# Deeper weight staging in the latent front end, a look-ahead in the norm-and-transpose stage, and result stores moved into the MLP stage

A Trainium2 kernel in raw Bass, reviewed for correctness before it was run.

## The reference

~~~python
import math
import jax, jax.numpy as jnp
from jax import lax
import numpy as np
D_MODEL = 1024
BATCH = 1
SEQ = 1024
DEPTH = 1
DEC_BATCH = 8
DEC_SEQ = 8
PAST_LEN = 4096
PAGE_SIZE = 128
N_META = 16
N_HEADS = 8
QK_NOPE = 64
QK_ROPE = 32
QK_HEAD = QK_NOPE + QK_ROPE
V_HEAD = D_MODEL // N_HEADS
Q_LORA = 3 * D_MODEL // 8
KV_LORA = D_MODEL // 4
POOL_WIDTH = D_MODEL // 2
POOL_WINDOWS = (2, 4, 8, 16)
POOL_GROUPS = len(POOL_WINDOWS)
POOL_GROUP_WIDTH = POOL_WIDTH // POOL_GROUPS
POOL_GROUP_OUT = D_MODEL // POOL_GROUPS
POOL_STATE = max(POOL_WINDOWS) - 1
D_FF = 4 * D_MODEL
ROPE_BASE = 10000.0
EPS = 1e-6
Q_BLOCK = 128
SCALE = QK_HEAD ** -0.5
IN_WIDTHS = (POOL_WIDTH, Q_LORA, KV_LORA, QK_ROPE, 2 * D_MODEL)
D_IN = sum(IN_WIDTHS)
IN_SPLITS = tuple(int(s) for s in np.cumsum(IN_WIDTHS)[:-1])
kernel_name = "hybrid_pool_mla_decoder_step"
def rms_norm(x, g):
    xf = x.astype(jnp.float32)
    y = xf * lax.rsqrt(jnp.mean(xf * xf, axis=-1, keepdims=True) + EPS)
    return (y * g.astype(jnp.float32)).astype(x.dtype)
def head_gain(g_nope, g_rope_pair):
    return jnp.concatenate([g_nope, g_rope_pair, g_rope_pair])
def rope_tables(pos):
    inv = ROPE_BASE ** (-jnp.arange(0, QK_ROPE, 2, dtype=jnp.float32) / QK_ROPE)
    ang = pos.astype(jnp.float32)[:, None] * inv[None, :]
    cos = jnp.concatenate([jnp.cos(ang), jnp.cos(ang)], axis=-1)
    sin = jnp.concatenate([jnp.sin(ang), jnp.sin(ang)], axis=-1)
    return cos, sin
def apply_rope(x, cos, sin):
    xf = x.astype(jnp.float32)
    x1, x2 = xf[..., :QK_ROPE // 2], xf[..., QK_ROPE // 2:]
    rot = jnp.concatenate([-x2, x1], axis=-1)
    return (xf * cos + rot * sin).astype(x.dtype)
def mixer_inputs(xn, pos, w_in, g_q_lat, w_uq, g_kv_lat, g_qn_nope, g_qn_rope):
    proj = xn @ w_in
    u_pool, q_lat, c_kv, k_r, gate_logits = jnp.split(proj, IN_SPLITS, axis=-1)
    cos, sin = rope_tables(pos)
    q = rms_norm(q_lat, g_q_lat) @ w_uq
    q = q.reshape(*xn.shape[:-1], N_HEADS, QK_HEAD)
    q = jnp.concatenate([q[..., :QK_NOPE], apply_rope(q[..., QK_NOPE:], cos[:, None, :], sin[:, None, :])], axis=-1)
    q = rms_norm(q, head_gain(g_qn_nope, g_qn_rope))
    c_kv = rms_norm(c_kv, g_kv_lat)
    k_r = apply_rope(k_r, cos, sin)
    return u_pool, q, c_kv, k_r, gate_logits
def mla_keys(c_kv, k_r, w_uk, g_kn_nope, g_kn_rope):
    k_nope = jnp.einsum('...tr,rhd->...thd', c_kv, w_uk)
    k_rope = jnp.broadcast_to(k_r[..., None, :], k_nope.shape[:-1] + (QK_ROPE,))
    k = jnp.concatenate([k_nope, k_rope], axis=-1)
    return rms_norm(k, head_gain(g_kn_nope, g_kn_rope))
def prompt_attention(q, c_kv, k_r, w_uk, w_uv, g_kn_nope, g_kn_rope):
    B, T = q.shape[0], q.shape[1]
    k = mla_keys(c_kv, k_r, w_uk, g_kn_nope, g_kn_rope)
    v = jnp.einsum('btr,rhv->bthv', c_kv, w_uv)
    n_blk = -(-T // Q_BLOCK)
    pad = n_blk * Q_BLOCK - T
    qb = jnp.pad(q, ((0, 0), (0, pad), (0, 0), (0, 0)))
    qb = qb.reshape(B, n_blk, Q_BLOCK, N_HEADS, QK_HEAD).transpose(1, 0, 2, 3, 4)
    k_pos = jnp.arange(T)
    def block(args):
        qi, blk = args
        q_pos = blk * Q_BLOCK + jnp.arange(Q_BLOCK)
        s = jnp.einsum('bqhd,bkhd->bhqk', qi, k, preferred_element_type=jnp.float32) * SCALE
        s = jnp.where(k_pos[None, :] <= q_pos[:, None], s, -jnp.inf)
        p = jax.nn.softmax(s, axis=-1).astype(v.dtype)
        return jnp.einsum('bhqk,bkhv->bqhv', p, v)
    o = lax.map(block, (qb, jnp.arange(n_blk)))
    o = o.transpose(1, 0, 2, 3, 4).reshape(B, n_blk * Q_BLOCK, N_HEADS * V_HEAD)
    return o[:, :T]
def sample_attention(q, c_new, kr_new, cache_kv_latent, cache_k_rope, page_table,
                     w_uk, w_uv, g_kn_nope, g_kn_rope):
    past = page_table.shape[1] * PAGE_SIZE
    S = q.shape[1]
    k_pos = jnp.arange(past + S)
    q_pos = past + jnp.arange(S)
    mask = k_pos[None, :] <= q_pos[:, None]
    def one_seq(args):
        pt, qi, ci, kri = args
        c_all = jnp.concatenate([cache_kv_latent[pt].reshape(past, KV_LORA).astype(ci.dtype), ci], axis=0)
        kr_all = jnp.concatenate([cache_k_rope[pt].reshape(past, QK_ROPE).astype(kri.dtype), kri], axis=0)
        k = mla_keys(c_all, kr_all, w_uk, g_kn_nope, g_kn_rope)
        s = jnp.einsum('qhd,khd->hqk', qi, k, preferred_element_type=jnp.float32) * SCALE
        s = jnp.where(mask[None], s, -jnp.inf)
        p = jax.nn.softmax(s, axis=-1).astype(c_all.dtype)
        ctx = jnp.einsum('hqk,kr->qhr', p, c_all)
        return jnp.einsum('qhr,rhv->qhv', ctx, w_uv).reshape(S, N_HEADS * V_HEAD)
    return lax.map(one_seq, (page_table, q, c_new, kr_new))
def pool_mixer(u, prefix, pos, w_pool_map, pool_scale):
    B, T = u.shape[0], u.shape[1]
    full = jnp.concatenate([prefix, u], axis=1).astype(jnp.float32)
    cs = jnp.concatenate([jnp.zeros((B, 1, POOL_WIDTH), jnp.float32), jnp.cumsum(full, axis=1)], axis=1)
    start = POOL_STATE + 1
    means = []
    for g, w in enumerate(POOL_WINDOWS):
        c0, c1 = g * POOL_GROUP_WIDTH, (g + 1) * POOL_GROUP_WIDTH
        win = cs[:, start:start + T, c0:c1] - cs[:, start - w:start - w + T, c0:c1]
        cnt = jnp.minimum(w, pos + 1).astype(jnp.float32)[None, :, None]
        means.append(win / cnt)
    d = (jnp.concatenate(means, axis=-1) - u.astype(jnp.float32)).astype(u.dtype)
    d = d.reshape(B, T, POOL_GROUPS, POOL_GROUP_WIDTH)
    out = jnp.einsum('btgc,gcd->btgd', d, w_pool_map).reshape(B, T, D_MODEL)
    return out * pool_scale
def merge_and_mlp(x, pool_out, attn_out, gate_logits, w_o, g_mlp, w_ff1, w_ff2):
    g = jax.nn.sigmoid(gate_logits.astype(jnp.float32)).astype(x.dtype)
    g_pool, g_att = g[..., :D_MODEL], g[..., D_MODEL:]
    h = x + (g_pool * pool_out + g_att * attn_out) @ w_o
    z = jax.nn.relu(rms_norm(h, g_mlp) @ w_ff1)
    return h + (z * z) @ w_ff2
def setup_inputs(seed: int = 0) -> dict:
    key = jax.random.key(seed)
    ks = jax.random.split(key, 26)
    n_pages = PAST_LEN // PAGE_SIZE
    n_used = DEC_BATCH * n_pages
    n_phys = n_used + n_used // 4
    f32 = jnp.float32
    def nrm(k, shape, scale):
        return jax.random.normal(k, shape, f32) * scale
    def gain(k, n):
        return 1.0 + 0.1 * jax.random.normal(k, (n,), f32)
    page_table = jax.random.permutation(ks[5], n_phys)[:n_used].reshape(DEC_BATCH, n_pages).astype(jnp.int32)
    return {
        "x_prompt": nrm(ks[0], (BATCH, SEQ, D_MODEL), 1.0),
        "x_sample": nrm(ks[1], (DEC_BATCH, DEC_SEQ, D_MODEL), 1.0),
        "cache_kv_latent": nrm(ks[2], (n_phys, PAGE_SIZE, KV_LORA), 1.0),
        "cache_k_rope": nrm(ks[3], (n_phys, PAGE_SIZE, QK_ROPE), 1.0),
        "state_pool": nrm(ks[4], (DEC_BATCH, POOL_STATE, POOL_WIDTH), 1.0),
        "page_table": page_table,
        "meta_tokens": nrm(ks[6], (N_META, D_MODEL), 1.0),
        "g_attn": gain(ks[7], D_MODEL),
        "w_in": nrm(ks[8], (D_MODEL, D_IN), D_MODEL ** -0.5),
        "g_q_lat": gain(ks[9], Q_LORA),
        "w_uq": nrm(ks[10], (Q_LORA, N_HEADS * QK_HEAD), Q_LORA ** -0.5),
        "g_kv_lat": gain(ks[11], KV_LORA),
        "g_qn_nope": gain(ks[12], QK_NOPE),
        "g_qn_rope": gain(ks[13], QK_ROPE // 2),
        "w_uk": nrm(ks[14], (KV_LORA, N_HEADS, QK_NOPE), KV_LORA ** -0.5),
        "g_kn_nope": gain(ks[15], QK_NOPE),
        "g_kn_rope": gain(ks[16], QK_ROPE // 2),
        "w_uv": nrm(ks[17], (KV_LORA, N_HEADS, V_HEAD), KV_LORA ** -0.5),
        "w_pool_map": nrm(ks[18], (POOL_GROUPS, POOL_GROUP_WIDTH, POOL_GROUP_OUT), POOL_GROUP_WIDTH ** -0.5),
        "pool_scale": gain(ks[19], D_MODEL),
        "w_o": nrm(ks[20], (D_MODEL, D_MODEL), D_MODEL ** -0.5),
        "g_mlp": gain(ks[21], D_MODEL),
        "w_ff1": nrm(ks[22], (D_MODEL, D_FF), D_MODEL ** -0.5),
        "w_ff2": nrm(ks[23], (D_FF, D_MODEL), D_FF ** -0.5),
    }
def reference(x_prompt, x_sample, cache_kv_latent, cache_k_rope, state_pool, page_table,
              meta_tokens, g_attn, w_in, g_q_lat, w_uq, g_kv_lat, g_qn_nope, g_qn_rope,
              w_uk, g_kn_nope, g_kn_rope, w_uv, w_pool_map, pool_scale, w_o, g_mlp, w_ff1, w_ff2):
    B = x_prompt.shape[0]
    meta = jnp.broadcast_to(meta_tokens.astype(x_prompt.dtype)[None], (B, N_META, D_MODEL))
    xp = jnp.concatenate([meta, x_prompt], axis=1)
    T = xp.shape[1]
    pos_p = jnp.arange(T)
    xn_p = rms_norm(xp, g_attn)
    u_p, q_p, c_p, kr_p, gl_p = mixer_inputs(xn_p, pos_p, w_in, g_q_lat, w_uq, g_kv_lat, g_qn_nope, g_qn_rope)
    pool_p = pool_mixer(u_p, jnp.zeros((B, POOL_STATE, POOL_WIDTH), u_p.dtype), pos_p, w_pool_map, pool_scale)
    att_p = prompt_attention(q_p, c_p, kr_p, w_uk, w_uv, g_kn_nope, g_kn_rope)
    y_full = merge_and_mlp(xp, pool_p, att_p, gl_p, w_o, g_mlp, w_ff1, w_ff2)
    y_prompt = y_full[:, N_META:]
    pool_state_prompt = u_p[:, T - POOL_STATE:]
    past = page_table.shape[1] * PAGE_SIZE
    S = x_sample.shape[1]
    pos_s = past + jnp.arange(S)
    xn_s = rms_norm(x_sample, g_attn)
    u_s, q_s, c_s, kr_s, gl_s = mixer_inputs(xn_s, pos_s, w_in, g_q_lat, w_uq, g_kv_lat, g_qn_nope, g_qn_rope)
    prefix = state_pool.astype(u_s.dtype)
    pool_s = pool_mixer(u_s, prefix, pos_s, w_pool_map, pool_scale)
    att_s = sample_attention(q_s, c_s, kr_s, cache_kv_latent, cache_k_rope, page_table,
                             w_uk, w_uv, g_kn_nope, g_kn_rope)
    y_sample = merge_and_mlp(x_sample, pool_s, att_s, gl_s, w_o, g_mlp, w_ff1, w_ff2)
    pool_state_sample = jnp.concatenate([prefix, u_s], axis=1)[:, -POOL_STATE:]
    return (y_prompt, y_sample, c_p, kr_p, pool_state_prompt, c_s, kr_s, pool_state_sample)
_drawn_inputs = setup_inputs
def setup_inputs(seed=0):
    import zlib
    import numpy as np
    out = dict(_drawn_inputs(seed))
    spreads = {}
    factors = {'cache_kv_latent': 4.093,
     'cache_k_rope': 7.526,
     'g_q_lat': 8.0,
     'g_qn_nope': 8.0,
     'g_qn_rope': 8.0,
     'g_kn_nope': 8.0,
     'g_kn_rope': 8.0}
    for name, (base, spread) in spreads.items():
        noise = np.random.default_rng([zlib.crc32(name.encode()), seed]).standard_normal(out[name].shape)
        drawn = base * np.exp(spread * noise) if base else spread * noise
        out[name] = __import__('jax').numpy.asarray(drawn.astype(out[name].dtype))
    for name, factor in factors.items():
        out[name] = (out[name] * factor).astype(out[name].dtype)
    return out
~~~

## The kernel before

This version passed the check below.

Parts that the change does not touch are left out, as marked.

~~~python
from contextlib import ExitStack
import numpy as np
import concourse.bass as bass
from concourse import mybir
from concourse.alu_op_type import AluOpType as ALU
ACT = mybir.ActivationFunctionType
F32 = mybir.dt.float32
F32R = mybir.dt.float32r
I32 = mybir.dt.int32
AX = mybir.AxisListType
RMAX = bass.bass_isa.ReduceOp.max
P = 128
D = 1024
KD = D // P
SEQ = 1024
META = 16
TP = SEQ + META
NSEQ = 8
NNEW = 8
TS = NSEQ * NNEW
H = 8
NOPE = 64
ROPE = 32
QK = NOPE + ROPE
QL = 384
KV = 256
LAT = QL + KV + ROPE
POOL = 512
VH = 128
FF = 4096
PAST = 4096
PAGE = 128
NPAGE = PAST // PAGE
GP = 4
NG = NSEQ * NPAGE // GP
GS = NPAGE // GP
RING = 2 * GS
LAG = GS + 3
WINDOWS = (2, 4, 8, 16)
STATE = 15
SCALE = float(QK) ** -0.5
EPS = 1e-6
NEG = -1e30
TOK = SEQ + TS
TOKM = TOK + META
INNER_ROPE_TILES = 10
# ... lines 47 to 56 left out
def allocator(nc, ctx):
    def sb(name, shape, dt=F32):
        return ctx.enter_context(nc.sbuf_tensor(name, list(shape), dt))
    def sem(name):
        return nc.alloc_semaphore(name)
# ... lines 62 to 75 left out
def load_constants(nc, A, C):
    with ExitStack() as ctx:
# ... lines 78 to 83 left out
        def _(sp):
# ... lines 85 to 88 left out
            sp.dma_start(C["pages"][:], A["page_table"].rearrange("(a b) n -> a (b n)", a=1)).then_inc(const_in, 16)
            for k, (nope, rope) in enumerate((("g_qn_nope", "g_qn_rope"), ("g_kn_nope", "g_kn_rope"))):
                sp.dma_start(gq[0:NOPE, k:k + 1], col(A[nope])).then_inc(const_in, 16)
                for half in range(2):
# ... lines 93 to 101 left out
                                    base=0, pattern=[[-1, P]], channel_multiplier=1)
        @block.vector
        def _(dve):
            dve.wait_ge(const_in, 16 * 15)
            nc.vector.tensor_tensor(C["gqk"][:], gq[:, 0:1], gq[:, 1:2], ALU.mult)
            nc.vector.tensor_tensor(C["gqk_rope"][:], C["gr"][:, 0:1], C["gr"][:, 1:2], ALU.mult)
def front(nc, A, C, ps, tag, tiles, wlh, wll, w_uq, w_uk, cT, qT, kT, qk, ckr):
    N = len(tiles)
    NP = min(2, N)
    with ExitStack() as ctx:
        sb, sem = stage_allocator(nc, ctx)
        n = lambda s: f"{tag}_{s}"
        x = sb(n("x"), [P, NP, D])
        xn = sb(n("xn"), [P, D])
        junk = sb(n("junk"), [P, D])
        hsq = sb(n("hsq"), [P, 2 * H * QK])
        xTh = sb(n("xTh"), [P, KD, P], F32R)
        xTl = sb(n("xTl"), [P, KD, P], F32R)
        lat = sb(n("lat"), [P, LAT])
        qln = sb(n("qln"), [P, QL])
        rt = sb(n("rt"), [P, 2, H, ROPE])
        krt = sb(n("krt"), [P, 2, ROPE])
        qlT = sb(n("qlT"), [P, 3, P])
        st = sb(n("st"), [P, N, 96])
        wraw = sb(n("wraw"), [P, 2, LAT])
        x_in = [sem(n(f"x_in{i}")) for i in range(2)]
        w_in = [sem(n(f"w_in{i}")) for i in range(2)]
        uq_in = sem(n("uq_in"))
        wh_done, wl_done = sem(n("wh_done")), sem(n("wl_done"))
        out_done = [sem(n(f"out{i}")) for i in range(2)]
        names = ("ssx", "vx", "sx", "rx", "xnd", "xtp", "xth", "xtl", "latp", "latc", "ss2", "v2", "s2", "r2",
                 "latn", "ropek", "ctp", "qltc", "ctc", "qkp", "qkc", "ropet", "roped", "sq", "ssh", "vh", "sh",
                 "rh", "norm", "qtp", "ktp", "qtc", "ktc")
        s = {k: sem(n(k)) for k in names}
        block = ctx.enter_context(nc.Block())
        w_lat = A["w_in"][:, POOL:POOL + LAT].rearrange("(k p) n -> p k n", p=P)
        has_q = [t[4] is not None for t in tiles]
        with_q = lambda i: sum(has_q[:max(i, 0)])
# ... lines 140 to 142 left out
        def four(ap, r):
            return ap.rearrange("p (a b) -> p a b", b=P)[:, :, 0:r]
        @block.sync
        def _(sp):
            for i, (src, r, *_rest) in enumerate(tiles):
                wait_past(sp, s["xnd"], i - 1)
                sp.dma_start(x[0:r, i % 2, :], src).then_inc(x_in[i % 2], 16)
                if i == 0:
                    for k in range(KD):
                        wait_past(sp, wl_done, k - 1)
                        sp.dma_start(wraw[:, k % 2, :], w_lat[:, k, :]).then_inc(w_in[k % 2], 16)
                    sp.dma_start(w_uq[:], A["w_uq"].rearrange("(k p) n -> p k n", p=P)).then_inc(uq_in, 16)
                    sp.dma_start(w_uk[:], A["w_uk"].rearrange("(k p) h d -> p k (h d)", p=P)).then_inc(uq_in, 16)
        @block.gpsimd
        def _(pool):
            for i, (_s, r, _t, _c, _q, c_out, kr_out) in enumerate(tiles):
                pool.wait_ge(s["ropek"], i + 1)
                pool.dma_start(c_out, ckr[0:r, i % 2, 0:KV]).then_inc(out_done[i % 2], 16)
                pool.dma_start(kr_out, ckr[0:r, i % 2, KV:KV + ROPE]).then_inc(out_done[i % 2], 16)
            for j in range(2):
# ... lines 163 to 165 left out
        def _(act):
            for g in range(-1, N + 2):
# ... lines 168 to 179 left out
                if i < N:
                    r = tiles[i][1]
                    act.wait_ge(x_in[i % 2], 16 * (i // 2 + 1))
                    wait_past(act, s["ss2"], 2 * (i - 1))
                    nc.scalar.activation(junk[0:r, :], x[0:r, i % 2, :], ACT.Square,
                                         accum_out=st[0:r, i, 0:1]).then_inc(s["ssx"], 1)
                    act.wait_ge(s["vx"], i + 1)
                    nc.scalar.activation(st[0:r, i, 2:3], st[0:r, i, 1:2], ACT.Sqrt).then_inc(s["sx"], 1)
                    if i == 0:
                        for k in range(KD):
                            act.wait_ge(w_in[k % 2], 16 * (k // 2 + 1))
                            nc.scalar.activation(wlh[:, k, :], wraw[:, k % 2, :], ACT.Copy).then_inc(wh_done, 1)
                i = g - 2
                if 0 <= i < N:
                    r, par = tiles[i][1], i % NP
                    act.wait_ge(s["qkc"], 3 * i + 3)
                    act.wait_ge(s["roped"], 2 * i + 2)
                    wait_past(act, s["ssh"], i)
                    nc.scalar.activation(hsq[0:r, :], qk[0:r, par].rearrange("p a h d -> p (a h d)"),
                                         ACT.Square).then_inc(s["sq"], 1)
                    act.wait_ge(s["vh"], i + 1)
                    nc.scalar.activation(st[0:r, i, 48:64], st[0:r, i, 32:48], ACT.Sqrt).then_inc(s["sh"], 1)
                i = g
                if 0 <= i < N:
# ... lines 204 to 206 left out
                    nc.scalar.activation(lat[0:r, 0:QL], ps[0:r, 2, 0:QL], ACT.Copy).then_inc(s["latc"], 1)
                    nc.scalar.activation(lat[0:r, QL:LAT], ps[0:r, 3, 0:LAT - QL], ACT.Copy).then_inc(s["latc"], 1)
                    act.wait_ge(s["latc"], 2 * i + 2)
                    act.wait_ge(s["ssx"], min(i + 2, N))
                    nc.scalar.activation(junk[0:r, 0:QL], lat[0:r, 0:QL], ACT.Square,
                                         accum_out=st[0:r, i, 3:4]).then_inc(s["ss2"], 1)
                    nc.scalar.activation(junk[0:r, QL:QL + KV], lat[0:r, QL:QL + KV], ACT.Square,
                                         accum_out=st[0:r, i, 4:5]).then_inc(s["ss2"], 1)
                i = g + 1
                if i < N:
# ... lines 217 to 222 left out
                if 0 <= i < N:
                    r = tiles[i][1]
                    act.wait_ge(s["v2"], 2 * i + 2)
                    nc.scalar.activation(st[0:r, i, 7:9], st[0:r, i, 5:7], ACT.Sqrt).then_inc(s["s2"], 1)
                i = g - 2
                if 0 <= i < N and has_q[i]:
# ... lines 229 to 244 left out
        def _(dve):
            def rope_of(tt, r):
                return C["rope"][0:r, 64 * tt:64 * tt + 32], C["rope"][0:r, 64 * tt + 32:64 * tt + 64]
            for g in range(-1, N + 2):
                i = g + 1
                if i < N:
                    r = tiles[i][1]
                    dve.wait_ge(s["ssx"], i + 1)
                    nc.vector.tensor_scalar(st[0:r, i, 1:2], st[0:r, i, 0:1], 1.0 / D, EPS, ALU.mult, ALU.add).then_inc(s["vx"], 1)
                i = g - 2
                if 0 <= i < N:
# ... lines 256 to 265 left out
                    dve.wait_ge(s["ropet"], 3 * i + 3)
                    nc.vector.tensor_tensor(q_rope, rt[0:r, 0], rt[0:r, 1], ALU.add).then_inc(s["roped"], 1)
                    nc.vector.tensor_copy(qk[0:r, par, 1, :, NOPE:QK], b32(ckr[0:r, i % 2, KV:KV + ROPE], ROPE)).then_inc(s["roped"], 1)
                i = g + 1
                if i < N:
                    r = tiles[i][1]
                    dve.wait_ge(s["sx"], i + 1)
                    nc.vector.reciprocal(st[0:r, i, 9:10], st[0:r, i, 2:3]).then_inc(s["rx"], 1)
                    dve.wait_ge(s["rx"], i + 1)
                    wait_past(dve, s["xtp"], 2 * i)
                    nc.vector.scalar_tensor_tensor(out=xn[0:r, :], in0=x[0:r, i % 2, :], scalar=st[0:r, i, 9:10],
                                                   in1=C["g_attn"][0:r, :], op0=ALU.mult, op1=ALU.mult).then_inc(s["xnd"], 1)
                    if i == 0:
                        for k in range(KD):
                            dve.wait_ge(wh_done, k + 1)
                            nc.vector.tensor_tensor(wll[:, k, :], wraw[:, k % 2, :], f32(wlh[:, k, :]),
                                                    ALU.subtract).then_inc(wl_done, 1)
                i = g - 2
                if 0 <= i < N:
                    r, par = tiles[i][1], i % NP
                    S = lambda a, b, i=i, r=r: st[0:r, i, a:b]
                    dve.wait_ge(s["sq"], i + 1)
                    nc.vector.tensor_reduce(S(16, 32), hsq[0:r, :].rearrange("p (h d) -> p h d", d=QK), AX.X,
                                            ALU.add).then_inc(s["ssh"], 1)
                    dve.wait_ge(s["ssh"], i + 1)
                    nc.vector.tensor_scalar(S(32, 48), S(16, 32), 1.0 / QK, EPS, ALU.mult, ALU.add).then_inc(s["vh"], 1)
                    dve.wait_ge(s["sh"], i + 1)
                    nc.vector.reciprocal(S(64, 80), S(48, 64)).then_inc(s["rh"], 1)
# ... lines 294 to 298 left out
                if 0 <= i < N:
                    r = tiles[i][1]
                    dve.wait_ge(s["ss2"], 2 * i + 2)
                    nc.vector.tensor_scalar(st[0:r, i, 5:6], st[0:r, i, 3:4], 1.0 / QL, EPS, ALU.mult, ALU.add).then_inc(s["v2"], 1)
                    nc.vector.tensor_scalar(st[0:r, i, 6:7], st[0:r, i, 4:5], 1.0 / KV, EPS, ALU.mult, ALU.add).then_inc(s["v2"], 1)
                i = g + 1
                if i < N:
# ... lines 306 to 311 left out
                if 0 <= i < N:
                    r, tt = tiles[i][1], tiles[i][2]
                    cos, sin = rope_of(tt, r)
                    dve.wait_ge(s["s2"], i + 1)
                    nc.vector.reciprocal(st[0:r, i, 10:12], st[0:r, i, 7:9]).then_inc(s["r2"], 1)
                    dve.wait_ge(s["r2"], i + 1)
                    if i >= 2:
# ... lines 319 to 328 left out
                    nc.vector.tensor_tensor(ckr[0:r, i % 2, KV:KV + ROPE], krt[0:r, 0, :], krt[0:r, 1, :],
                                            ALU.add).then_inc(s["ropek"], 1)
                i = g - 2
                if 0 <= i < N:
# ... lines 333 to 346 left out
        def _(pe):
# ... lines 348 to 358 left out
            for g in range(-1, N + 2):
                i = g
                if 0 <= i < N:
                    r = tiles[i][1]
                    pe.wait_ge(s["xtl"], 2 * i + 2)
                    if i == 0:
                        pe.wait_ge(wl_done, KD)
                    else:
                        pe.wait_ge(s["ctc"], i)
# ... lines 368 to 399 left out
                if 0 <= i < N:
                    pe.wait_ge(s["norm"], i + 1)
                    pe.wait_ge(s["xtl"], 2 * min(g + 2, N))
                    transpose_heads(i, 0)
                i = g
# ... lines 405 to 418 left out
def sample_prepare(nc, C, ps, B):
    with ExitStack() as ctx:
# ... lines 421 to 484 left out
        def _(sp):
# ... lines 486 to 490 left out
            for j in range(GP):
                for part, src in ((0, qrh), (1, qrl)):
                    sp.dma_start(f32(B["qrz"][ROPE * j:ROPE * (j + 1), :, part, j, :]), f32(src[:])).then_inc(moved, 16)
            sp.wait_ge(moved, 16 * (NSEQ + 2 * GP))
        @block.tensor
# ... lines 496 to 518 left out
def sample_attention(nc, A, C, ps, B):
    HQ = H * NNEW
    with ExitStack() as ctx:
# ... lines 522 to 543 left out
        S = {k: sem("sa_" + k) for k in (
# ... lines 545 to 630 left out
        def act_step(act, k, g, lap, valid, loading):
# ... lines 632 to 638 left out
            if valid(2):
# ... lines 640 to 642 left out
                nc.scalar.activation(low[:, k % 2, :], ps[:, 5 + k % 2, GP * HQ:2 * GP * HQ], ACT.Copy).then_inc(S["low"], 1)
                act.wait_ge(S["var"], g - 1)
                if valid(4):
                    act.wait_ge(S["rinv"], g - 3)
                nc.scalar.activation(sd[:, k % 2, :], var[:, k % 2, :], ACT.Sqrt).then_inc(S["sd"], 1)
            if (k - 3) % GS == GS - 1 and valid(3):
                act.wait_ge(S["shifted"], seq_of(lap, k, 3) + 1)
                half = prob[:, ((k - 3) % RING) // GS].rearrange("p t n -> p (t n)")
                nc.scalar.activation(half, half, ACT.Exp, scale=SCALE).then_inc(S["exp"], 1)
            if valid(1):
                for j in range(GP):
                    act.wait_ge(S["kn"], 4 * g + (j - 3))
                    if valid(2) or j >= 2:
                        act.wait_ge(S["ssq"], 4 * g + (j - 5))
                    nc.scalar.activation(sq[:, j % 2, :], ps[:, 3 + j % 2, :], ACT.Square).then_inc(S["sq"], 1)
        def dve_step(dve, k, g, lap, valid, loading):
            if loading:
# ... lines 660 to 675 left out
            if valid(2):
# ... lines 677 to 685 left out
                nc.vector.tensor_tensor(summed[:, k % 2, :], ps[:, 5 + k % 2, 0:GP * HQ], low[:, k % 2, :],
                                        ALU.add).then_inc(S["summed"], 1)
                dve.wait_ge(S["summed"], g - 1)
                nc.vector.tensor_tensor(
# ... lines 690 to 701 left out
            if valid(1):
                p1 = (k - 1) % 2
                for j in range(GP):
                    dve.wait_ge(S["sq"], 4 * g + (j - 3))
                    nc.vector.tensor_reduce(ss[:, p1, j * H:(j + 1) * H], sq[:, j % 2, :].rearrange("p (h d) -> p h d", d=NOPE),
                                            AX.X, ALU.add).then_inc(S["ssq"], 1)
                dve.wait_ge(S["krsq"], g)
                nc.vector.tensor_reduce(krss[:, p1, :], krsq[:, p1, :, :], AX.X, ALU.add).then_inc(S["krss"], 1)
                dve.wait_ge(S["krss"], g)
                nc.vector.tensor_scalar(krv[:, p1, :], krss[:, p1, :], 1.0 / QK, EPS, ALU.mult, ALU.add).then_inc(S["krv"], 1)
                dve.wait_ge(S["krv"], g)
                dve.wait_ge(S["ssq"], 4 * g)
                nc.vector.scalar_tensor_tensor(out=var[:, p1, :].rearrange("p (t h) -> p t h", h=H),
                                               in0=ss[:, p1, :].rearrange("p (t h) -> p t h", h=H), scalar=1.0 / QK,
                                               in1=krv[:, p1, :].unsqueeze(2).broadcast_to([P, GP, H]),
                                               op0=ALU.mult, op1=ALU.add).then_inc(S["var"], 1)
        def pool_step(pool, k, g, lap, valid, loading):
            if loading:
# ... lines 720 to 768 left out
def prompt_attention(nc, A, C, ps, cT, kT, oT):
    NK = TP // P + 1
    QC = 512
# ... lines 772 to 781 left out
    NB = len(blocks)
    last_of = {qc: max(i for i, b in enumerate(blocks) if b[0] == qc) for qc in range(SEQ // QC)}
    G = H * NB
# ... lines 785 to 807 left out
    with ExitStack() as ctx:
# ... lines 809 to 824 left out
        S = {k: sem("pa_" + k) for k in ("late0", "late", "const", "c_hi", "c_lo", "w_hi", "w_lo", "qk_hi", "k_lo", "q_lo",
# ... lines 826 to 847 left out
        def _(sp):
            for rc in range(2):
                if rc:
                    sp.wait_ge(S["w_lo"], rc)
                sp.dma_start(w_raw, A["w_uv"].rearrange("(k p) h d -> p k (h d)", p=P)[:, rc, :]).then_inc(w_in, 16)
            for h in range(H):
                sp.wait_ge(S["row_lo"], h + 1)
# ... lines 855 to 857 left out
        def _(act):
            nc.scalar.activation(cTh[:], cT[:], ACT.Copy).then_inc(S["c_hi"], 1)
            for rc in range(2):
                act.wait_ge(w_in, 16 * (rc + 1))
                nc.scalar.activation(w_h[:, rc, :], w_raw, ACT.Copy).then_inc(S["w_hi"], 1)
            for g in range(-NB, G):
# ... lines 864 to 876 left out
                if h < H and s < 2:
                    if h >= 2 and s == 0:
                        act.wait_ge(S["scores"], NB * (h - 1))
                    src, hi, _lo = sources(h)[s]
                    nc.scalar.activation(hi[0:QK, h % 2, :], src, ACT.Copy).then_inc(S["qk_hi"], 1)
                for n, (kind, p, i) in side_in[g]:
                    if kind == "value":
# ... lines 884 to 1026 left out
def norm_transpose(nc, C, ps, tag, tiles, gain, load_gain, dst_h, dst_l):
    N = len(tiles)
    with ExitStack() as ctx:
# ... lines 1030 to 1036 left out
        S = {k: sem(f"{tag}_{k}") for k in ("ss", "var", "sd", "r", "xn", "tp", "hi", "lo")}
        block = ctx.enter_context(nc.Block())
        need = [0, 0]
        arrive = []
        for i, (pieces, *_r) in enumerate(tiles):
            need[i % 2] += 16 * len(pieces or [])
            arrive.append(need[i % 2])
        src = lambda i: ring[:, i % 2, :] if ring is not None else tiles[i][1]
        @block.sync
        def _(sp):
            if load_gain is not None:
                sp.dma_start(gain[:], row(load_gain).broadcast_to([P, D])).then_inc(g_in, 16)
            for i, (pieces, _t, _r, _c) in enumerate(tiles):
                if pieces and i >= 2:
                    sp.wait_ge(S["xn"], i - 1)
                for a, b, dram in pieces or []:
                    sp.dma_start(ring[a:b, i % 2, :], dram).then_inc(x_in[i % 2], 16)
        @block.scalar
        def _(act):
            for i in range(N + 1):
                if i < N:
                    r = tiles[i][2]
                    if arrive[i]:
                        act.wait_ge(x_in[i % 2], arrive[i])
                    nc.scalar.activation(junk[0:r, :], src(i)[0:r, :], ACT.Square, accum_out=st[0:r, i, 0:1]).then_inc(S["ss"], 1)
                    act.wait_ge(S["var"], i + 1)
                    nc.scalar.activation(st[0:r, i, 2:3], st[0:r, i, 1:2], ACT.Sqrt).then_inc(S["sd"], 1)
                if i >= 1:
                    j = i - 1
                    r, c0 = tiles[j][2:]
                    for half in range(2):
                        act.wait_ge(S["tp"], 2 * j + half + 1)
                        nc.scalar.activation(dst_h[:, 4 * half:4 * half + 4, c0:c0 + r],
                                             ps[:, 2 * (j % 2) + half, :].rearrange("p (a b) -> p a b", b=P)[:, :, 0:r],
                                             ACT.Copy).then_inc(S["hi"], 1)
        @block.vector
        def _(dve):
            if load_gain is not None:
                dve.wait_ge(g_in, 16)
            for i in range(N + 1):
                if i < N:
                    r = tiles[i][2]
                    dve.wait_ge(S["ss"], i + 1)
                    nc.vector.tensor_scalar(st[0:r, i, 1:2], st[0:r, i, 0:1], 1.0 / D, EPS, ALU.mult, ALU.add).then_inc(S["var"], 1)
                    dve.wait_ge(S["sd"], i + 1)
                    nc.vector.reciprocal(st[0:r, i, 3:4], st[0:r, i, 2:3]).then_inc(S["r"], 1)
                    dve.wait_ge(S["r"], i + 1)
                    if i >= 2:
                        dve.wait_ge(S["tp"], 2 * i - 2)
                    nc.vector.scalar_tensor_tensor(out=xn[0:r, i % 2, :], in0=src(i)[0:r, :], scalar=st[0:r, i, 3:4],
                                                   in1=gain[0:r, :], op0=ALU.mult, op1=ALU.mult).then_inc(S["xn"], 1)
                if i >= 1:
                    j = i - 1
                    r, c0 = tiles[j][2:]
                    for half in range(2):
                        dve.wait_ge(S["hi"], 2 * j + half + 1)
                        nc.vector.tensor_tensor(dst_l[:, 4 * half:4 * half + 4, c0:c0 + r],
                                                ps[:, 2 * (j % 2) + half, :].rearrange("p (a b) -> p a b", b=P)[:, :, 0:r],
                                                f32(dst_h[:, 4 * half:4 * half + 4, c0:c0 + r]),
                                                ALU.subtract).then_inc(S["lo"], 1)
        @block.tensor
# ... lines 1098 to 1108 left out
def merge(nc, A, C, ps, xh, xl, oT, y):
    NB = 3
    groups_m = [(368 * i, 368 * (i + 1)) for i in range(3)]
    groups = [(0, 368), (368, 736), (736, TOK)]
    with ExitStack() as ctx:
# ... lines 1114 to 1129 left out
        S = {k: sem("m_" + k) for k in ("wh", "wl", "proj", "up", "uc", "prevp", "prevc", "pool_d", "chain", "sig",
# ... lines 1131 to 1136 left out
        NCH = len(cols)
        @block.sync
        def _(sp):
# ... lines 1140 to 1143 left out
            for c in range(NCH):
                if c >= 2:
                    sp.wait_ge(S["wl"], c - 1)
                sp.dma_start(raw[:, c % 2], w_all[:, :, cols[c]:cols[c] + P]).then_inc(w_in[c % 2], 16)
            sp.dma_start(y["state_s"][:, 0:STATE - NNEW, :], A["state_pool"][:, NNEW:STATE, :]).then_inc(S["tailo"], 16)
            sp.wait_ge(S["tailc"], 2)
# ... lines 1150 to 1202 left out
        def _(act):
            def split(c):
                act.wait_ge(w_in[c % 2], 16 * (c // 2 + 1))
                if c >= 2:
                    act.wait_ge(S["proj"], c - 1)
# ... lines 1208 to 1236 left out
        def _(dve):
# ... lines 1238 to 1270 left out
            for j in range(KD):
# ... lines 1272 to 1283 left out
                dve.wait_ge(S["gp"], 3 * j + 3)
                nc.vector.tensor_tensor(oT[:, j, :], oT[:, j, :], gate[:, 0, :], ALU.add).then_inc(S["ga"], 1)
                if 7 + 2 * j < NCH:
                    split(7 + 2 * j)
def output_projection(nc, A, ps, m, h, x_into_h):
    tiles = [(t, P) for t in range(8)] + [(8, TS)]
    with ExitStack() as ctx:
# ... lines 1291 to 1298 left out
        S = {k: sem("o_" + k) for k in ("mh", "ml", "wh", "wl", "p", "h")}
# ... lines 1300 to 1302 left out
        def _(sp):
            for half in range(2):
                for k in range(KD):
                    i = KD * half + k
                    if i >= 4:
                        sp.wait_ge(S["wl"], i - 3)
                    sp.dma_start(raw[:, i % 4, :], w_o[:, k, 512 * half:512 * half + 512]).then_inc(w_in[i % 4], 16)
        @block.gpsimd
        def _(pool):
            pool.wait_ge(S["ml"], KD)
            for dst, src in x_into_h:
                pool.dma_start(dst, src).then_inc(x_in, 16)
        @block.scalar
        def _(act):
            for half in range(2):
                if half:
                    act.wait_ge(S["p"], 9)
                for k in range(KD):
                    i = KD * half + k
                    if not half:
                        nc.scalar.activation(mh[:, k, :], m[:, k, :], ACT.Copy).then_inc(S["mh"], 1)
                    act.wait_ge(w_in[i % 4], 16 * (i // 4 + 1))
                    nc.scalar.activation(wh[:, k, :], raw[:, i % 4, :], ACT.Copy).then_inc(S["wh"], 1)
        @block.vector
        def _(dve):
            for half in range(2):
# ... lines 1329 to 1335 left out
                if not half:
                    dve.wait_ge(x_in, 16 * 2)
                for i, (t, r) in enumerate(tiles):
                    n = 9 * half + i
                    dve.wait_ge(S["p"], n + 1)
                    part = h[t][0:r, 512 * half:512 * half + 512]
                    nc.vector.tensor_tensor(part, part, ps[0:r, n % 8, :], ALU.add).then_inc(S["h"], 1)
        @block.tensor
        def _(pe):
            for half in range(2):
                for i, (t, r) in enumerate(tiles):
                    n = 9 * half + i
                    if n >= 8:
                        pe.wait_ge(S["h"], n - 7)
                    for k in range(KD):
                        if i == 0:
                            pe.wait_ge(S["wl"], KD * half + k + 1)
                            if not half:
                                pe.wait_ge(S["ml"], k + 1)
                        last = three_pass(nc, ps[0:r, n % 8, :], mh[:, k, P * t:P * t + r], ml[:, k, P * t:P * t + r],
                                          wh[:, k, :], wl[:, k, :], k == 0, k == KD - 1)
                    last.then_inc(S["p"], 1)
def mlp(nc, A, ps, xh, xl, h):
    FB = 256
    NF = FF // FB
    NGR = 3
    LAP = 2 * NGR
    groups = [(0, (0, 1, 2)), (384, (3, 4, 5)), (768, (6, 7, 8))]
    width = [384, 384, TOK - 768]
    pieces = [[(t, hf) for t in g for hf in range(2)] for _c, g in groups]
    with ExitStack() as ctx:
        sb, sem = stage_allocator(nc, ctx)
        raw1 = sb("f_raw1", [P, KD, FB])
        raw2 = sb("f_raw2", [P, 2, D])
        w1h = sb("f_w1h", [P, 2, KD, FB], F32R)
        w1l = sb("f_w1l", [P, 2, KD, FB], F32R)
        w2h = sb("f_w2h", [P, 2, D], F32R)
        w2l = sb("f_w2l", [P, 2, D], F32R)
        z = sb("f_z", [P, 2, 384])
        zh = sb("f_zh", [P, 2, 2, 384], F32R)
        zl = sb("f_zl", [P, 2, 2, 384], F32R)
        in1, in2 = sem("f_in1"), sem("f_in2")
        S = {k: sem("f_" + k) for k in ("w1h", "w1l", "w2h", "w2l", "p1", "relu", "z", "zh", "zl", "p2", "y")}
        block = ctx.enter_context(nc.Block())
        w1 = A["w_ff1"].rearrange("(k p) f -> p k f", p=P)
        w2 = A["w_ff2"].rearrange("(c p) n -> p c n", p=P)
        NS = NF * NGR
        @block.sync
        def _(sp):
            def load(fb):
                sp.dma_start(raw1[:], w1[:, :, bass.ds(fb * FB, FB)]).then_inc(in1, 16)
                return sp.dma_start(raw2[:], w2[:, bass.ds(fb * 2, 2), :])
            load(0).then_inc(in2, 16)
            with sp.Fori(1, NF) as fb:
                sp.wait_ge(S["w1l"], fb)
                sp.wait_ge(S["w2l"], fb)
                load(fb).then_inc(in2, 16)
        def steps(emit):
            def program(eng):
                for t in range(LAP):
                    emit(eng, t, t, 0, lambda x, t=t: 0 <= t - x, True)
                with eng.Fori(1, NS // LAP) as lap:
                    for k in range(LAP):
                        emit(eng, k, lap * LAP + k, lap, lambda x: True, True)
                for t in range(NS, NS + 3):
                    emit(eng, t % LAP, t, t // LAP, lambda x, t=t: t - x < NS, False)
            return program
        def rows(t):
            return TS if t == 8 else P
        def pe_step(pe, k, t, lap, valid, more):
            if valid(2):
                n, par, wp = (k - 2) % NGR, k % 2, ((k - 2) % LAP) // NGR
                fb = lap * 2 + (k - 2) // NGR
                pe.wait_ge(S["w1l"], fb + 1)
                c0, w = groups[n][0], width[n]
# ... lines 1411 to 1433 left out
        def act_step(act, k, t, lap, valid, more):
# ... lines 1435 to 1440 left out
            if more and k % NGR == 1:
                fb = lap * 2 + k // NGR
                act.wait_ge(in1, 16 * (fb + 1))
                if valid(6):
                    act.wait_ge(S["p1"], 6 * fb - 6)
                nc.scalar.activation(w1h[:, k // NGR], raw1[:], ACT.Copy).then_inc(S["w1h"], 1)
            if valid(2):
                n, par = (k - 2) % NGR, k % 2
# ... lines 1449 to 1459 left out
        def dve_step(dve, k, t, lap, valid, more):
            if k % NGR == 0 and valid(3):
                dve.wait_ge(S["w2h"], lap * 2 + k // NGR)
                nc.vector.tensor_tensor(w2l[:], raw2[:], f32(w2h[:]), ALU.subtract).then_inc(S["w2l"], 1)
            if more and k % NGR == 1:
                dve.wait_ge(S["w1h"], lap * 2 + (k // NGR + 1))
                nc.vector.tensor_tensor(w1l[:, k // NGR], raw1[:], f32(w1h[:, k // NGR]), ALU.subtract).then_inc(S["w1l"], 1)
            if valid(2):
                n, par = (k - 2) % NGR, k % 2
                w = width[n]
                for a in range(2):
# ... lines 1471 to 1476 left out
            if valid(3):
                n = (k - 3) % NGR
                for i, (tile, half) in enumerate(pieces[n]):
                    bank = 4 + (6 * ((k - 3) % LAP) + i) % 4
                    r = rows(tile)
                    part = h[tile][0:r, 512 * half:512 * half + 512]
                    dve.wait_ge(S["p2"], 6 * t + (i - 17))
                    nc.vector.tensor_tensor(part, part, ps[0:r, bank, :], ALU.add).then_inc(S["y"], 1)
        block.tensor(steps(pe_step))
        block.scalar(steps(act_step))
        block.vector(steps(dve_step))
def store(nc, transfers):
    with nc.cleanup_on_exit(), nc.Block() as block:
        stored = nc.alloc_semaphore("stored")
        @block.sync
        def _(sp):
            for dst, src in transfers:
                sp.dma_start(dst, src).then_inc(stored, 16)
            sp.wait_ge(stored, 16 * len(transfers))
def program(nc, A, y):
    with ExitStack() as whole:
        sb, _sem = allocator(nc, whole)
        ps = whole.enter_context(nc.psum_tensor("ps", [P, 8, 512], F32))
        C = {
            "ident": sb("ident", [P, P]), "rope": sb("rope", [P, INNER_ROPE_TILES * 64]),
            "g_attn": sb("g_attn_b", [P, D]), "g_ql": sb("g_ql_b", [P, QL]), "g_kv": sb("g_kv_b", [P, KV]),
            "gqk": sb("gqk", [QK, 1]), "gr": sb("gr", [ROPE, 2]), "gqk_rope": sb("gqk_rope", [ROPE, 1]),
            "pages": sb("pages", [1, NSEQ * NPAGE], I32),
        }
        load_constants(nc, A, C)
        oT8 = sb("oT8", [P, H, TS])
        xs = A["x_sample"].rearrange("b q n -> (b q) n")
        with ExitStack() as ctx:
            sb, _sem = allocator(nc, ctx)
            B = {
                "w_uk": sb("w_uk", [P, 2, H * NOPE]), "qT": sb("s_qT", [QK, H, TS]), "kT": sb("s_kT", [QK, H, TS]),
                "qk": sb("s_qk", [P, 1, 2, H, QK]), "ckr": sb("s_ckr", [P, 2, KV + ROPE]),
            }
            with ExitStack() as inner:
                sbi, _sem = allocator(nc, inner)
                wlh, wll = sbi("s_wlh", [P, KD, LAT], F32R), sbi("s_wll", [P, KD, LAT], F32R)
# ... lines 1518 to 1529 left out
            with nc.sbuf_tensor("s_w_uv", [P, 2, D], F32) as w_uv:
                sample_values(nc, A, C, ps, B, w_uv, oT8)
        with ExitStack() as rest:
# ... lines 1533 to 1550 left out
            with nc.Block() as block:
                @block.vector
                def _(dve):
                    nc.vector.tensor_copy(oT[:, :, SEQ:TOK], oT8[:])
            with ExitStack() as ctx:
                sb, _sem = allocator(nc, ctx)
                xh, xl = sb("xh", [P, KD, TOKM], F32R), sb("xl", [P, KD, TOKM], F32R)
                tiles = [([(0, P, xp[t])], None, P, P * t) for t in range(8)]
                tiles.append(([(0, TS, xs), (TS, TS + META, A["meta_tokens"])], None, TS + META, SEQ))
                norm_transpose(nc, C, ps, "nx", tiles, C["g_attn"], None, xh, xl)
                merge(nc, A, C, ps, xh, xl, oT, y)
            with ExitStack() as ctx:
                sb, _sem = allocator(nc, ctx)
                h07 = oT[:].rearrange("p h n -> p (h n)")[:, 0:8 * D].rearrange("p (t n) -> p t n", n=D)
                h8 = sb("h8", [P, D])
                h = [h07[:, t, :] for t in range(8)] + [h8[:]]
                output_projection(nc, A, ps, oT, h, [(h07, A["x_prompt"].rearrange("b (t p) n -> p (b t) n", p=P)),
                                                     (h8[0:TS, :], xs)])
                hh, hl = sb("hh", [P, KD, TOK], F32R), sb("hl", [P, KD, TOK], F32R)
                tiles = [(None, h[t], P, P * t) for t in range(8)] + [(None, h[8], TS, SEQ)]
                norm_transpose(nc, C, ps, "nh", tiles, C["g_attn"], A["g_mlp"], hh, hl)
                mlp(nc, A, ps, hh, hl, h)
                store(nc, [(y["y_p"].rearrange("b (t p) n -> p (b t) n", p=P), h07),
                           (y["y_s"].rearrange("b q n -> (b q) n"), h8[0:TS, :])])
_INS = ["x_prompt", "x_sample", "cache_kv_latent", "cache_k_rope", "state_pool", "page_table", "meta_tokens", "g_attn",
        "w_in", "g_q_lat", "w_uq", "g_kv_lat", "g_qn_nope", "g_qn_rope", "w_uk", "g_kn_nope", "g_kn_rope", "w_uv",
        "w_pool_map", "pool_scale", "w_o", "g_mlp", "w_ff1", "w_ff2"]
_OUTS = [("y_p", (1, SEQ, D)), ("y_s", (NSEQ, NNEW, D)), ("c_p", (1, TP, KV)), ("kr_p", (1, TP, ROPE)),
         ("state_p", (1, STATE, POOL)), ("c_s", (TS, KV)), ("kr_s", (TS, ROPE)), ("state_s", (NSEQ, STATE, POOL))]
def kernel(**inputs):
    import concourse.bacc as bacc
    from concourse.bass_utils import run_bass_kernel_spmd
    nc = bacc.Bacc("TRN2", target_bir_lowering=False, num_devices=1)
    arrays, A, y = {}, {}, {}
    for name in _INS:
        a = np.ascontiguousarray(inputs[name])
        arrays["in_" + name] = a
        A[name] = nc.dram_tensor("in_" + name, a.shape, mybir.dt.from_np(a.dtype), kind="ExternalInput").ap()
    table = rope_table()
    arrays["rope_table"] = table
    A["rope_table"] = nc.dram_tensor("rope_table", table.shape, F32, kind="ExternalInput").ap()
    for name, shape in _OUTS:
        y[name] = nc.dram_tensor("out_" + name, shape, F32, kind="ExternalOutput").ap()
# ... lines 1594 to 1600 left out
~~~

## The change

The change hides latency in three stages. In `front`, the staging ring for raw latent weights grows from two slots to three, so weight loads run further ahead of the high/low split. In `norm_transpose`, the sum of squares and the variance of tile i+1 are issued while tile i is still being finished, so ScalarE and VectorE wait on each other less. The separate `store` stage is removed, and the MLP's sync program stores each group of output tiles as soon as its last accumulation is counted in `y`.

~~~diff
--- before.py
+++ after.py
@@ -107,8 +107,9 @@
             nc.vector.tensor_tensor(C["gqk_rope"][:], C["gr"][:, 0:1], C["gr"][:, 1:2], ALU.mult)
 def front(nc, A, C, ps, tag, tiles, wlh, wll, w_uq, w_uk, cT, qT, kT, qk, ckr):
     N = len(tiles)
     NP = min(2, N)
+    WR = 3
     with ExitStack() as ctx:
         sb, sem = stage_allocator(nc, ctx)
         n = lambda s: f"{tag}_{s}"
         x = sb(n("x"), [P, NP, D])
@@ -122,11 +123,11 @@
         rt = sb(n("rt"), [P, 2, H, ROPE])
         krt = sb(n("krt"), [P, 2, ROPE])
         qlT = sb(n("qlT"), [P, 3, P])
         st = sb(n("st"), [P, N, 96])
-        wraw = sb(n("wraw"), [P, 2, LAT])
+        wraw = sb(n("wraw"), [P, WR, LAT])
         x_in = [sem(n(f"x_in{i}")) for i in range(2)]
-        w_in = [sem(n(f"w_in{i}")) for i in range(2)]
+        w_in = [sem(n(f"w_in{i}")) for i in range(WR)]
         uq_in = sem(n("uq_in"))
         wh_done, wl_done = sem(n("wh_done")), sem(n("wl_done"))
         out_done = [sem(n(f"out{i}")) for i in range(2)]
         names = ("ssx", "vx", "sx", "rx", "xnd", "xtp", "xth", "xtl", "latp", "latc", "ss2", "v2", "s2", "r2",
@@ -148,10 +149,10 @@
                 wait_past(sp, s["xnd"], i - 1)
                 sp.dma_start(x[0:r, i % 2, :], src).then_inc(x_in[i % 2], 16)
                 if i == 0:
                     for k in range(KD):
-                        wait_past(sp, wl_done, k - 1)
-                        sp.dma_start(wraw[:, k % 2, :], w_lat[:, k, :]).then_inc(w_in[k % 2], 16)
+                        wait_past(sp, wl_done, k - WR + 1)
+                        sp.dma_start(wraw[:, k % WR, :], w_lat[:, k, :]).then_inc(w_in[k % WR], 16)
                     sp.dma_start(w_uq[:], A["w_uq"].rearrange("(k p) n -> p k n", p=P)).then_inc(uq_in, 16)
                     sp.dma_start(w_uk[:], A["w_uk"].rearrange("(k p) h d -> p k (h d)", p=P)).then_inc(uq_in, 16)
         @block.gpsimd
         def _(pool):
@@ -186,10 +187,10 @@
                     act.wait_ge(s["vx"], i + 1)
                     nc.scalar.activation(st[0:r, i, 2:3], st[0:r, i, 1:2], ACT.Sqrt).then_inc(s["sx"], 1)
                     if i == 0:
                         for k in range(KD):
-                            act.wait_ge(w_in[k % 2], 16 * (k // 2 + 1))
-                            nc.scalar.activation(wlh[:, k, :], wraw[:, k % 2, :], ACT.Copy).then_inc(wh_done, 1)
+                            act.wait_ge(w_in[k % WR], 16 * (k // WR + 1))
+                            nc.scalar.activation(wlh[:, k, :], wraw[:, k % WR, :], ACT.Copy).then_inc(wh_done, 1)
                 i = g - 2
                 if 0 <= i < N:
                     r, par = tiles[i][1], i % NP
                     act.wait_ge(s["qkc"], 3 * i + 3)
@@ -277,9 +278,9 @@
                                                    in1=C["g_attn"][0:r, :], op0=ALU.mult, op1=ALU.mult).then_inc(s["xnd"], 1)
                     if i == 0:
                         for k in range(KD):
                             dve.wait_ge(wh_done, k + 1)
-                            nc.vector.tensor_tensor(wll[:, k, :], wraw[:, k % 2, :], f32(wlh[:, k, :]),
+                            nc.vector.tensor_tensor(wll[:, k, :], wraw[:, k % WR, :], f32(wlh[:, k, :]),
                                                     ALU.subtract).then_inc(wl_done, 1)
                 i = g - 2
                 if 0 <= i < N:
                     r, par = tiles[i][1], i % NP
@@ -1052,14 +1053,19 @@
                 for a, b, dram in pieces or []:
                     sp.dma_start(ring[a:b, i % 2, :], dram).then_inc(x_in[i % 2], 16)
         @block.scalar
         def _(act):
-            for i in range(N + 1):
-                if i < N:
+            for i in range(-1, N + 1):
+                if i + 1 < N:
+                    r = tiles[i + 1][2]
+                    if arrive[i + 1]:
+                        act.wait_ge(x_in[(i + 1) % 2], arrive[i + 1])
+                    if i >= 0:
+                        act.wait_ge(S["ss"], i + 1)
+                    nc.scalar.activation(junk[0:r, :], src(i + 1)[0:r, :], ACT.Square,
+                                         accum_out=st[0:r, i + 1, 0:1]).then_inc(S["ss"], 1)
+                if 0 <= i < N:
                     r = tiles[i][2]
-                    if arrive[i]:
-                        act.wait_ge(x_in[i % 2], arrive[i])
-                    nc.scalar.activation(junk[0:r, :], src(i)[0:r, :], ACT.Square, accum_out=st[0:r, i, 0:1]).then_inc(S["ss"], 1)
                     act.wait_ge(S["var"], i + 1)
                     nc.scalar.activation(st[0:r, i, 2:3], st[0:r, i, 1:2], ACT.Sqrt).then_inc(S["sd"], 1)
                 if i >= 1:
                     j = i - 1
@@ -1072,20 +1078,23 @@
         @block.vector
         def _(dve):
             if load_gain is not None:
                 dve.wait_ge(g_in, 16)
-            for i in range(N + 1):
-                if i < N:
+            for i in range(-1, N + 1):
+                if 0 <= i < N:
                     r = tiles[i][2]
-                    dve.wait_ge(S["ss"], i + 1)
-                    nc.vector.tensor_scalar(st[0:r, i, 1:2], st[0:r, i, 0:1], 1.0 / D, EPS, ALU.mult, ALU.add).then_inc(S["var"], 1)
                     dve.wait_ge(S["sd"], i + 1)
                     nc.vector.reciprocal(st[0:r, i, 3:4], st[0:r, i, 2:3]).then_inc(S["r"], 1)
                     dve.wait_ge(S["r"], i + 1)
                     if i >= 2:
                         dve.wait_ge(S["tp"], 2 * i - 2)
                     nc.vector.scalar_tensor_tensor(out=xn[0:r, i % 2, :], in0=src(i)[0:r, :], scalar=st[0:r, i, 3:4],
                                                    in1=gain[0:r, :], op0=ALU.mult, op1=ALU.mult).then_inc(S["xn"], 1)
+                if i + 1 < N:
+                    r = tiles[i + 1][2]
+                    dve.wait_ge(S["ss"], i + 2)
+                    nc.vector.tensor_scalar(st[0:r, i + 1, 1:2], st[0:r, i + 1, 0:1], 1.0 / D, EPS, ALU.mult,
+                                            ALU.add).then_inc(S["var"], 1)
                 if i >= 1:
                     j = i - 1
                     r, c0 = tiles[j][2:]
                     for half in range(2):
@@ -1354,9 +1363,9 @@
                                 pe.wait_ge(S["ml"], k + 1)
                         last = three_pass(nc, ps[0:r, n % 8, :], mh[:, k, P * t:P * t + r], ml[:, k, P * t:P * t + r],
                                           wh[:, k, :], wl[:, k, :], k == 0, k == KD - 1)
                     last.then_inc(S["p"], 1)
-def mlp(nc, A, ps, xh, xl, h):
+def mlp(nc, A, ps, xh, xl, h, results):
     FB = 256
     NF = FF // FB
     NGR = 3
     LAP = 2 * NGR
@@ -1373,9 +1382,9 @@
         w2l = sb("f_w2l", [P, 2, D], F32R)
         z = sb("f_z", [P, 2, 384])
         zh = sb("f_zh", [P, 2, 2, 384], F32R)
         zl = sb("f_zl", [P, 2, 2, 384], F32R)
-        in1, in2 = sem("f_in1"), sem("f_in2")
+        in1, in2, stored = sem("f_in1"), sem("f_in2"), sem("f_stored")
         S = {k: sem("f_" + k) for k in ("w1h", "w1l", "w2h", "w2l", "p1", "relu", "z", "zh", "zl", "p2", "y")}
         block = ctx.enter_context(nc.Block())
         w1 = A["w_ff1"].rearrange("(k p) f -> p k f", p=P)
         w2 = A["w_ff2"].rearrange("(c p) n -> p c n", p=P)
@@ -1389,8 +1398,12 @@
             with sp.Fori(1, NF) as fb:
                 sp.wait_ge(S["w1l"], fb)
                 sp.wait_ge(S["w2l"], fb)
                 load(fb).then_inc(in2, 16)
+            for n, (dst, src) in enumerate(results):
+                sp.wait_ge(S["y"], 6 * (NS - NGR) + 6 * min(n + 1, NGR))
+                sp.dma_start(dst, src).then_inc(stored, 16)
+            sp.wait_ge(stored, 16 * len(results))
         def steps(emit):
             def program(eng):
                 for t in range(LAP):
                     emit(eng, t, t, 0, lambda x, t=t: 0 <= t - x, True)
@@ -1484,16 +1497,8 @@
                     nc.vector.tensor_tensor(part, part, ps[0:r, bank, :], ALU.add).then_inc(S["y"], 1)
         block.tensor(steps(pe_step))
         block.scalar(steps(act_step))
         block.vector(steps(dve_step))
-def store(nc, transfers):
-    with nc.cleanup_on_exit(), nc.Block() as block:
-        stored = nc.alloc_semaphore("stored")
-        @block.sync
-        def _(sp):
-            for dst, src in transfers:
-                sp.dma_start(dst, src).then_inc(stored, 16)
-            sp.wait_ge(stored, 16 * len(transfers))
 def program(nc, A, y):
     with ExitStack() as whole:
         sb, _sem = allocator(nc, whole)
         ps = whole.enter_context(nc.psum_tensor("ps", [P, 8, 512], F32))
@@ -1568,11 +1573,11 @@
                                                      (h8[0:TS, :], xs)])
                 hh, hl = sb("hh", [P, KD, TOK], F32R), sb("hl", [P, KD, TOK], F32R)
                 tiles = [(None, h[t], P, P * t) for t in range(8)] + [(None, h[8], TS, SEQ)]
                 norm_transpose(nc, C, ps, "nh", tiles, C["g_attn"], A["g_mlp"], hh, hl)
-                mlp(nc, A, ps, hh, hl, h)
-                store(nc, [(y["y_p"].rearrange("b (t p) n -> p (b t) n", p=P), h07),
-                           (y["y_s"].rearrange("b q n -> (b q) n"), h8[0:TS, :])])
+                y_p = y["y_p"].rearrange("b (t p) n -> p (b t) n", p=P)
+                mlp(nc, A, ps, hh, hl, h, [(y_p[:, 0:3, :], h07[:, 0:3, :]), (y_p[:, 3:6, :], h07[:, 3:6, :]),
+                                           (y_p[:, 6:8, :], h07[:, 6:8, :]), (y["y_s"].rearrange("b q n -> (b q) n"), h8[0:TS, :])])
 _INS = ["x_prompt", "x_sample", "cache_kv_latent", "cache_k_rope", "state_pool", "page_table", "meta_tokens", "g_attn",
         "w_in", "g_q_lat", "w_uq", "g_kv_lat", "g_qn_nope", "g_qn_rope", "w_uk", "g_kn_nope", "g_kn_rope", "w_uv",
         "w_pool_map", "pool_scale", "w_o", "g_mlp", "w_ff1", "w_ff2"]
 _OUTS = [("y_p", (1, SEQ, D)), ("y_s", (NSEQ, NNEW, D)), ("c_p", (1, TP, KV)), ("kr_p", (1, TP, ROPE)),
~~~

## The check

The check is the build for the chip, then a run in the instruction-level simulator with its race detector on. The run must end, and the outputs must be finite and agree with the reference within bounds. The ways it can end:

A. it passes
B. a data race: two accesses to the same memory (SBUF, PSUM or DRAM) that nothing orders, a PSUM bank conflict among them
C. a semaphore race: a wait that different increments can meet, or an increment or clear that is not ordered with a wait and can change what the wait sees
D. deadlock or hang: instructions wait on each other for ever, whether the build finds the cycle, the simulator stops, or the run times out
E. NaN or inf turns up in an output or on the way
F. wrong values: finite, but they differ from the reference by more than the check allows
G. a read of memory that was never written or still holds another tile's data, or an access out of bounds
H. the build refuses the kernel: no space, an operand or instruction that the hardware rules do not allow, or a check of the builder such as low-precision accumulation
I. the chip stops the program with an error

## The review, before the run

**Stores inside `mlp`.** `h07` and `h8` are written by VectorE's `part + ps` adds and read by the new DMAs. The only order between them is `sp.wait_ge(S["y"], 6 * (NS - NGR) + 6 * min(n + 1, NGR))`.

- NF = 16, so NS = 48. The add runs for t = 3..50, which is 48 steps of six pieces, so `y` ends at 288.
- The waits are 276, 282, 288 and 288. The last pass over group 0 is t = 48 with k = 0 and n = 0, and it brings `y` to 276. At t = 49 tiles 3–5 reach 282, and at t = 50 tiles 6–8 reach 288.
- The slices `0:3`, `3:6`, `6:8` and `h8[0:TS]` match those groups. No tile is written after its threshold.
- Adds still running on later tiles touch other bytes than the DMA reads. The DRAM rows 0–383, 384–767 and 768–1023 are disjoint.
- `y` is incremented by VectorE alone, in order. `stored` is waited only at its total, 64, so overlapping completions cannot satisfy it early.
- SP has no loads left after its `Fori`, so blocking on `y` starves nobody.

**`norm_transpose`, ScalarE.** Square(i+1) now precedes Sqrt(i).

- Squares share `junk`, and the old order through `var` no longer covers consecutive ones. The new `act.wait_ge(S["ss"], i + 1)` does: at trip i, exactly squares 0..i have been issued.
- The load of tile i+1 waits for `xn` ≥ i, which needs Sqrt(i-1) from the previous ScalarE trip. There is no cycle.
- A ring slot is refilled only after `xn` of its old tile. That instruction follows `sd`, `var` and `ss` of the same tile, so both readers have finished.
- `arrive[i + 1]` is used with the matching `x_in[(i + 1) % 2]`. Tile 8 needs 4·16 + 32 = 96, for its two pieces.

**`norm_transpose`, VectorE.** Trip i does xn(i), var(i+1), then the low parts of tile i-1.

- Trip -1 produces var(0) after `ss` ≥ 1. Trip N-2 produces var(N-1). Trip N only drains, so N increments meet N waits.
- Sqrt(i) waits for `var` ≥ i+1, made in VectorE trip i-1. That wait needs Square(i), issued at the start of ScalarE trip i-1.
- The copies of tile i-1 on ScalarE trip i need transposes of xn(i-1), which was issued a VectorE trip earlier.
- The order of xn against the low parts is unchanged, so reuse of the PSUM banks and of `xn[i % 2]` (`tp` ≥ 2i-2) keeps its old chain.
- The `st` columns for tiles i and i+1 do not overlap.

**`front` ring.** The load of chunk k waits for `wl_done` ≥ k-2.

- Chunk 3 waits for 1, chunk 7 for 5. Each means the subtract that last read slot k % 3 is complete. The ScalarE copy preceded that subtract through `wh_done`.
- `w_in[k % WR]` thresholds are 16, 32 and 48 over chunks 0, 3 and 6. Each later DMA on a semaphore is issued only after the earlier wait passed.
- All four index sites use `WR`; no `% 2` remains on `wraw`.

**Space, the least trusted place.** The third slot adds 672·4 = 2,688 bytes per partition. With nine prompt tiles, the front buffers come to about 50.3 KB. Constants and `oT8` are about 12.8 KB, the two weight splits 43.0 KB, and `oT` 34.8 KB.

The prompt-side allocations are not in view. If queries live in `oT`, as the `prompt_attention` signature suggests, then kT, cT, w_uq, w_uk, qk and ckr add about 69.5 KB. The total is about 210.4 KB (decimal), against the 212,992 bytes per partition that the Trainium skill's "SBUF — State Buffer" page leaves after the descriptor scratch. It fits on this estimate by about 2.5 KB; a fourth slot would not.

**Other points.** `store` has no other visible caller, and the only visible `mlp` call passes `results`. Two extra semaphores in separate stages are negligible. The arithmetic and dtypes are unchanged, so numerics should match the earlier version.

Chances: A 88%, B 3%, C 2%, D 2%, E 0.5%, F 1%, G 0.5%, H 2.5%, I 0.5%.

Forecast: A.

## The result

The version passed the check.

## An earlier try

An earlier version of this change failed with a data race:

~~~text
RaceCondition: Single-core race (core 0)
WRITE(nx_junk) without proper synchronization with prior op WRITE(nx_junk) which is Activation instruction #1052, but this WRITE is only synchronized with Activation instructions through #1051.
Prior Instruction I-13942 : ACT Activation wait:S[nx_in0]>=16 out=[dt.float32@nx_junk_set:[[1024, 128], [1, 1024]], dt.float32@nx_st_set:[[36, 128], [1, 1]]] in=[dt.float32@nx_x_set:[[2048, 128], [1, 1024]], 0, 1, 0] func=ActivationFunctionType.Square  update:S[nx_ss]++1
Current Instruction I-13944 : ACT Activation wait:S[nx_in1]>=16 out=[dt.float32@nx_junk_set:[[1024, 128], [1, 1024]], dt.float32@nx_st_set+4:[[36, 128], [1, 1]]] in=[dt.float32@nx_x_set+1024:[[2048, 128], [1, 1024]], 0, 1, 0] func=ActivationFunctionType.Square  update:S[nx_ss]++1
~~~

From that version to this one:

~~~diff
--- before.py
+++ after.py
@@ -1053,18 +1053,20 @@
                 for a, b, dram in pieces or []:
                     sp.dma_start(ring[a:b, i % 2, :], dram).then_inc(x_in[i % 2], 16)
         @block.scalar
         def _(act):
             for i in range(-1, N + 1):
                 if i + 1 < N:
                     r = tiles[i + 1][2]
                     if arrive[i + 1]:
                         act.wait_ge(x_in[(i + 1) % 2], arrive[i + 1])
+                    if i >= 0:
+                        act.wait_ge(S["ss"], i + 1)
                     nc.scalar.activation(junk[0:r, :], src(i + 1)[0:r, :], ACT.Square,
                                          accum_out=st[0:r, i + 1, 0:1]).then_inc(S["ss"], 1)
                 if 0 <= i < N:
                     r = tiles[i][2]
                     act.wait_ge(S["var"], i + 1)
                     nc.scalar.activation(st[0:r, i, 2:3], st[0:r, i, 1:2], ACT.Sqrt).then_inc(S["sd"], 1)
                 if i >= 1:
                     j = i - 1
                     r, c0 = tiles[j][2:]
~~~

## Which parts matter

Each of these was run through the same check:

- the change without its part at lines 152 to 191 (from `wait_past(sp, wl_done, k - 1)`) of the kernel before: read memory that it had not written, or went out of bounds ("RuntimeError: Attempt to read data for sbuf tensor fs_wraw (id: 38) accessed memory that's uninitialized")
- the change without its part at lines 281 to 1061 (from `nc.vector.tensor_tensor(wll[:, k, :], wraw[:, k % 2, :], f32(wlh[:, k,`) of the kernel before: failed with a data race ("RaceCondition: Single-core race (core 0) / WRITE(fs_wraw) without proper synchronization with prior op READ(fs_wraw) which is DVE instruction #8, but this WRITE is only synchronized with DVE instructions through #6. The current op is SDMA packets on HWDGE queue of SP (qSPDynamicHW) engines 0,1,2,3,4,5,6,7,8,9,10,11,12,13,14,15 (#19 on engine 0). / Prior Instruction I-195 : DVE TensorTensor wait:S[fs_wh_done]>=3 out=[dt.float32r@s_wll_set+1344:[[5376, 128], [1, 672]]] in=[dt.float32@fs_wraw_set:[[2016, 128], [1, 672]], dt.float32@s_wlh_set+1344:[[5376, 12")

## Why

**The scratch tile `junk` in `norm_transpose`.** Every Square writes its main output to `junk`, and visible code reads only the accumulator column in `st`.

In the old loop, Square(i) was followed by `act.wait_ge(S["var"], i + 1)`. The variance of tile i waits for `ss` ≥ i+1, so Square(i) had completed before Square(i+1) was issued.

The look-ahead removes that cover. On ScalarE trip i-1 the order is Square(i), then Sqrt(i-1), which waits only for `var` ≥ i. That proves squares 0..i-1 complete, not Square(i). Trip i then issues Square(i+1) onto the same bytes.

The earlier try failed here. Its error names two Squares on `nx_junk`, with accumulator outputs at `nx_st_set` and `nx_st_set+4`. The row of 36 elements is nine tiles of four, so these are tiles 0 and 1, issued on trips -1 and 0.

The only difference from that version is `act.wait_ge(S["ss"], i + 1)` under `if i >= 0`. At trip i exactly squares 0..i have been issued, so the wait covers the last one. Being on the same engine did not satisfy the detector; the wait did. The fault reported was write against write on scratch, and no run shows wrong values from it.

**The raw-weight ring in `front`.** The loads, the ScalarE copy and the VectorE subtract must agree on the slot.

With the load and copy left at two slots and the subtract at three, chunk 2's subtract reads slot 2, which nothing writes. The run reported an uninitialised read of `fs_wraw`.

With the subtract left at `k % 2`, chunk 2's subtract reads slot 0. The error fits: its output is at `s_wll_set+1344`, which is 2·672, and its input is at offset 0 of `fs_wraw_set`. The load of chunk 3 also goes to slot 0 and waits for only one subtract, `k - WR + 1` = 1. The synchronised count of #6 against #8 is that distance.

In the full change, chunk 3's wait names the subtract that last read slot 0, and `wh_done` puts the ScalarE copy before that subtract.

The second left-out part also reverts the ScalarE loop of `norm_transpose`. That run stopped in `front`, so it says nothing about that loop.

**The stores in `mlp`.** NS is 48. The last add of tiles 0–2 falls at t = 48, in the 46th step that adds, and brings `y` to 276. The next two steps give 282 and 288. `6 * (NS - NGR) + 6 * min(n + 1, NGR)` yields 276, 282, 288, 288, in the order of the slices `0:3`, `3:6`, `6:8` and `h8`. A threshold one group lower would let a store read tiles still being summed; that is not run. The last wait is for 64, the total of four DMAs, so completion order among them does not matter.

**Space.** The third slot adds 2,688 bytes per partition, and the build accepted it. How much room remains is not shown.

**What is not settled.** No run isolates the stores, the VectorE reordering or the `min` in the threshold. Those rest on the counts above and on the full version's pass. No timing is shown, so whether any part saves time is open.

## On a chip

The pass covers ordering under the simulator's rules and values under its arithmetic; no chip run is shown, so the accuracy of the Sqrt tables in `norm_transpose` and any speed gain stay open there. The page "DMA: Bandwidth & Descriptors" says that an intermediate count on a semaphore shared by DMAs in flight can be met before a given one of them has landed; the code waits on `stored` only at its full 64, so this hazard is avoided there.

## The review in hindsight

The forecast was right. The deciding step was that the old order through `var` "no longer covers consecutive ones" and that `act.wait_ge(S["ss"], i + 1)` does. The earlier try, which lacked exactly that line, failed on `nx_junk`. The review's ring argument also matches the two left-out runs: the mixed moduli gave the uninitialised read and the slot-0 race.

Two small points remain. "All four index sites use `WR`" is right as a count of lines: four changed lines hold five index expressions, three on `wraw` and two on `w_in`. The conclusion still holds.

The space estimate leaned on prompt-side allocations that are not printed. It was marked as an estimate, but "a fourth slot would not" turns on a few hundred bytes of that estimate and is not run. Space, named as the least trusted place, gave no trouble; the earlier version had failed in the reordered ScalarE loop, which the review checked and rightly cleared.

## What to carry to other kernels

When an instruction is hoisted a trip earlier, list every wait that used to stand between two uses of the same buffer, and check that one still covers the last use. A ScalarE or VectorE scratch output that nothing reads, such as the main output of an accumulating Square, still needs a wait or an explicit drain between its writes to pass this check, even when one engine makes them all. When a ring gets deeper, change the load, the arrival wait, every reader and the refill wait together: the runs with one side left behind gave an uninitialised read and a race.
